# GpSimd start-up of layer 0: an index table built by iota and a set of indirect DMA scatters into a new DRAM scratch tensor

A Trainium2 kernel in raw Bass, reviewed for correctness before it was run.

## The reference

~~~python
import math
import jax, jax.numpy as jnp
from jax import lax
import numpy as np
D_MODEL = 2048
BATCH = 1
SEQ = 256
DEPTH = 2
HEAD_DIM = 64
BLOCK = 128
GROUP_WIDTH = D_MODEL // 4
MIX_WIDTH = 4 * GROUP_WIDTH
ROPE_THETA = 10000.0
NEG_INF = -1e30
LN_EPS = 1e-5
RMS_EPS = 1e-5
A_HEADS = GROUP_WIDTH // HEAD_DIM
A_KV_HEADS = 2
SWA_WINDOW = 128
B_HEADS = GROUP_WIDTH // (2 * HEAD_DIM)
B_VDIM = 2 * HEAD_DIM
C_HEADS = GROUP_WIDTH // HEAD_DIM
DILATION_PAIRS = ((128, 1), (512, 4), (2048, 16))
D_HEADS = GROUP_WIDTH // HEAD_DIM
IDX_HEADS = 8
IDX_DIM = 64
DSA_TOPK_MAX = 256
PEER_HEADS = 8
PEER_TOPK = 16
N_KEYS = 128
N_EXPERTS = N_KEYS * N_KEYS
PEER_QDIM = 256
PEER_HALF = PEER_QDIM // 2
PEER_BLOCK = 128
ALPHA = (2 * DEPTH) ** 0.25
BETA = (8 * DEPTH) ** -0.25
IN_SPLITS = (
    A_HEADS * HEAD_DIM, A_KV_HEADS * HEAD_DIM, A_KV_HEADS * HEAD_DIM,
    B_HEADS * 2 * HEAD_DIM, B_HEADS * 2 * HEAD_DIM, B_HEADS * B_VDIM,
    C_HEADS * HEAD_DIM, C_HEADS * HEAD_DIM, C_HEADS * HEAD_DIM,
    D_HEADS * HEAD_DIM, HEAD_DIM, HEAD_DIM,
    IDX_HEADS * IDX_DIM, IDX_DIM, IDX_HEADS,
)
VALUE_SLOTS = (2, 5, 8, 11)
IN_WIDTH = sum(IN_SPLITS)
kernel_name = 'hybrid_headgroup_swa_diff_dilated_dsa_peer_deepnorm'
def layer_norm(x, g, b):
    xf = x.astype(jnp.float32)
    mu = jnp.mean(xf, -1, keepdims=True)
    var = jnp.mean(jnp.square(xf - mu), -1, keepdims=True)
    y = (xf - mu) * lax.rsqrt(var + LN_EPS)
    return (y * g.astype(jnp.float32) + b.astype(jnp.float32)).astype(x.dtype)
def rope_tables(seq_len):
    half = HEAD_DIM // 2
    inv_freq = ROPE_THETA ** (-jnp.arange(half, dtype=jnp.float32) / half)
    ang = jnp.arange(seq_len, dtype=jnp.float32)[:, None] * inv_freq[None, :]
    return jnp.cos(ang), jnp.sin(ang)
def apply_rope(t, cos, sin):
    half = t.shape[-1] // 2
    tf = t.astype(jnp.float32)
    t1, t2 = tf[..., :half], tf[..., half:]
    return jnp.concatenate([t1 * cos - t2 * sin, t1 * sin + t2 * cos], -1).astype(t.dtype)
def banded_attention(q, k, v, max_dist):
    b, hk, g, L, hd = q.shape
    nb = -(-L // BLOCK)
    pad = nb * BLOCK - L
    qp = jnp.pad(q, ((0, 0), (0, 0), (0, 0), (0, pad), (0, 0))).reshape(b, hk, g, nb, BLOCK, hd)
    def key_blocks(t):
        tp = jnp.pad(t, ((0, 0), (0, 0), (BLOCK, pad), (0, 0))).reshape(b, hk, nb + 1, BLOCK, t.shape[-1])
        return jnp.concatenate([tp[:, :, :-1], tp[:, :, 1:]], axis=3)
    kb, vb = key_blocks(k), key_blocks(v)
    s = jnp.einsum('bhgnqd,bhnkd->bhgnqk', qp.astype(jnp.float32), kb.astype(jnp.float32)) * HEAD_DIM ** -0.5
    qi = jnp.arange(BLOCK)[:, None] + BLOCK
    ki = jnp.arange(2 * BLOCK)[None, :]
    dist = qi - ki
    kabs = jnp.arange(nb)[:, None, None] * BLOCK - BLOCK + ki[None]
    mask = ((dist >= 0) & (dist <= max_dist))[None] & (kabs >= 0)
    s = jnp.where(mask, s, NEG_INF)
    m = jnp.max(s, -1)
    p = jnp.exp(s - m[..., None])
    l = jnp.sum(p, -1)
    acc = jnp.einsum('bhgnqk,bhnkd->bhgnqd', p, vb.astype(jnp.float32))
    acc = acc.reshape(b, hk, g, nb * BLOCK, -1)[..., :L, :]
    m = m.reshape(b, hk, g, nb * BLOCK)[..., :L]
    l = l.reshape(b, hk, g, nb * BLOCK)[..., :L]
    return acc, m, l
def fold_residues(t, dil):
    bsz, h, L = t.shape[:3]
    rest = t.shape[3:]
    t = t.reshape(bsz, h, L // dil, dil, *rest)
    t = jnp.moveaxis(t, 3, 1)
    return t.reshape(bsz * dil, h, L // dil, *rest)
def unfold_residues(t, batch, dil):
    bd, h, ld = t.shape[:3]
    rest = t.shape[3:]
    t = t.reshape(batch, dil, h, ld, *rest)
    t = jnp.moveaxis(t, 1, 3)
    return t.reshape(batch, h, ld * dil, *rest)
def dilated_mixture(q, k, v):
    bsz = q.shape[0]
    accs, ms, ls = [], [], []
    for window, dil in DILATION_PAIRS:
        acc, m, l = banded_attention(fold_residues(q, dil)[:, :, None], fold_residues(k, dil),
                                     fold_residues(v, dil), window // dil)
        accs.append(unfold_residues(acc[:, :, 0], bsz, dil))
        ms.append(unfold_residues(m[:, :, 0], bsz, dil))
        ls.append(unfold_residues(l[:, :, 0], bsz, dil))
    m_all = jnp.stack(ms)
    w = jnp.exp(m_all - jnp.max(m_all, 0))
    num = jnp.sum(w[..., None] * jnp.stack(accs), 0)
    den = jnp.sum(w * jnp.stack(ls), 0)
    return num / den[..., None]
def diff_attention(q1, q2, k1, k2, v, lam):
    bsz, h, L, hd = q1.shape
    nb = L // BLOCK
    kpos = jnp.arange(L)
    k1f, k2f, vf = k1.astype(jnp.float32), k2.astype(jnp.float32), v.astype(jnp.float32)
    scale = HEAD_DIM ** -0.5
    def blk(inp):
        qb1, qb2, n = inp
        qpos = n * BLOCK + jnp.arange(BLOCK)
        causal = kpos[None, :] <= qpos[:, None]
        s1 = jnp.where(causal, jnp.einsum('bhqd,bhkd->bhqk', qb1.astype(jnp.float32), k1f) * scale, NEG_INF)
        s2 = jnp.where(causal, jnp.einsum('bhqd,bhkd->bhqk', qb2.astype(jnp.float32), k2f) * scale, NEG_INF)
        a = jax.nn.softmax(s1, -1) - lam * jax.nn.softmax(s2, -1)
        return jnp.einsum('bhqk,bhkd->bhqd', a, vf)
    def to_blocks(t):
        return t.reshape(bsz, h, nb, BLOCK, t.shape[-1]).transpose(2, 0, 1, 3, 4)
    out = lax.map(blk, (to_blocks(q1), to_blocks(q2), jnp.arange(nb)))
    return out.transpose(1, 2, 0, 3, 4).reshape(bsz, h, L, -1)
def dsa_attention(q, k, v, iq, ik, iw, topk):
    bsz, h, L, hd = q.shape
    nb = L // BLOCK
    kpos = jnp.arange(L)
    ikf = ik.astype(jnp.float32)
    def blk(inp):
        qb, iqb, iwb, n = inp
        qpos = n * BLOCK + jnp.arange(BLOCK)
        sc = jax.nn.relu(jnp.einsum('bhqd,bsd->bqhs', iqb.astype(jnp.float32), ikf) * IDX_DIM ** -0.5)
        score = jnp.einsum('bqh,bqhs->bqs', iwb.astype(jnp.float32) * IDX_HEADS ** -0.5, sc)
        causal = kpos[None, :] <= qpos[:, None]
        score = jnp.where(causal[None], score, NEG_INF)
        _, idx = lax.top_k(score, topk)
        ksel = jax.vmap(lambda kk, ii: kk[ii])(k, idx).astype(jnp.float32)
        vsel = jax.vmap(lambda vv, ii: vv[ii])(v, idx).astype(jnp.float32)
        valid = idx <= qpos[None, :, None]
        s = jnp.einsum('bhqd,bqkd->bhqk', qb.astype(jnp.float32), ksel) * HEAD_DIM ** -0.5
        s = jnp.where(valid[:, None], s, NEG_INF)
        p = jax.nn.softmax(s, -1)
        return jnp.einsum('bhqk,bqkd->bhqd', p, vsel)
    def to_blocks(t):
        return t.reshape(bsz, t.shape[1], nb, BLOCK, t.shape[-1]).transpose(2, 0, 1, 3, 4)
    iwb = iw.reshape(bsz, nb, BLOCK, IDX_HEADS).transpose(1, 0, 2, 3)
    out = lax.map(blk, (to_blocks(q), to_blocks(iq), iwb, jnp.arange(nb)))
    return out.transpose(1, 2, 0, 3, 4).reshape(bsz, h, L, hd)
def hybrid_mixer(x, w_in, sinks, lam_p, sub_g, w_out, layer_idx, cos, sin):
    b, L, _ = x.shape
    proj = jnp.einsum('bld,dk->blk', x, w_in)
    points = [int(p) for p in np.cumsum(IN_SPLITS)[:-1]]
    (aq, ak, av, bq, bk, bv, cq, ck, cv, dq, dk, dv, iq, ik, iw) = jnp.split(proj, points, axis=-1)
    def heads(t, n):
        return t.reshape(b, L, n, -1).transpose(0, 2, 1, 3)
    def merge(o):
        return o.transpose(0, 2, 1, 3).reshape(b, L, -1)
    qa = apply_rope(heads(aq, A_HEADS), cos, sin).reshape(b, A_KV_HEADS, A_HEADS // A_KV_HEADS, L, HEAD_DIM)
    ka = apply_rope(heads(ak, A_KV_HEADS), cos, sin)
    va = heads(av, A_KV_HEADS)
    acc, m, l = banded_attention(qa, ka, va, SWA_WINDOW - 1)
    sink = sinks.astype(jnp.float32).reshape(1, A_KV_HEADS, -1, 1)
    m_all = jnp.maximum(m, sink)
    corr = jnp.exp(m - m_all)
    den = l * corr + jnp.exp(sink - m_all)
    oa = (acc * (corr / den)[..., None]).reshape(b, A_HEADS, L, HEAD_DIM)
    bq2 = bq.reshape(b, L, B_HEADS, 2, HEAD_DIM).transpose(3, 0, 2, 1, 4)
    bk2 = bk.reshape(b, L, B_HEADS, 2, HEAD_DIM).transpose(3, 0, 2, 1, 4)
    lam_init = 0.8 - 0.6 * math.exp(-0.3 * layer_idx)
    lp = lam_p.astype(jnp.float32)
    lam = jnp.exp(jnp.sum(lp[0] * lp[1])) - jnp.exp(jnp.sum(lp[2] * lp[3])) + lam_init
    ob = diff_attention(apply_rope(bq2[0], cos, sin), apply_rope(bq2[1], cos, sin),
                        apply_rope(bk2[0], cos, sin), apply_rope(bk2[1], cos, sin),
                        heads(bv, B_HEADS), lam)
    ob = ob * lax.rsqrt(jnp.mean(jnp.square(ob), -1, keepdims=True) + RMS_EPS) \
        * sub_g.astype(jnp.float32) * (1.0 - lam_init)
    oc = dilated_mixture(apply_rope(heads(cq, C_HEADS), cos, sin), apply_rope(heads(ck, C_HEADS), cos, sin),
                         heads(cv, C_HEADS))
    topk = min(DSA_TOPK_MAX, L // 4)
    od = dsa_attention(apply_rope(heads(dq, D_HEADS), cos, sin), apply_rope(dk, cos, sin), dv,
                       apply_rope(heads(iq, IDX_HEADS), cos, sin), apply_rope(ik, cos, sin), iw, topk)
    mixed = jnp.concatenate([merge(oa), merge(ob), merge(oc), merge(od)], -1).astype(x.dtype)
    return jnp.einsum('blk,kd->bld', mixed, w_out)
def peer_ffn(x, wq, sub_keys, u, v):
    b, L, d = x.shape
    q = jnp.einsum('bld,dk->blk', x, wq).reshape(b, L, PEER_HEADS, 2, PEER_HALF).astype(jnp.float32)
    s = jnp.einsum('blhpc,hpnc->blhpn', q, sub_keys.astype(jnp.float32))
    s1, i1 = lax.top_k(s[..., 0, :], PEER_TOPK)
    s2, i2 = lax.top_k(s[..., 1, :], PEER_TOPK)
    cand = (s1[..., :, None] + s2[..., None, :]).reshape(b, L, PEER_HEADS, PEER_TOPK * PEER_TOPK)
    cidx = (i1[..., :, None] * N_KEYS + i2[..., None, :]).reshape(b, L, PEER_HEADS, PEER_TOPK * PEER_TOPK)
    top_s, pos = lax.top_k(cand, PEER_TOPK)
    eidx = jnp.take_along_axis(cidx, pos, axis=-1)
    g = jax.nn.softmax(top_s, -1)
    n_sel = PEER_HEADS * PEER_TOPK
    nb = (b * L) // PEER_BLOCK
    xb = x.reshape(nb, PEER_BLOCK, d)
    eb = eidx.reshape(nb, PEER_BLOCK, n_sel)
    gb = g.reshape(nb, PEER_BLOCK, n_sel)
    def blk(inp):
        xt, et, gt = inp
        h = jnp.einsum('td,tkd->tk', xt, u[et]).astype(jnp.float32)
        a = gt * jax.nn.gelu(h, approximate=False)
        return jnp.einsum('tk,tkd->td', a.astype(v.dtype), v[et])
    out = lax.map(blk, (xb, eb, gb))
    return out.reshape(b, L, d).astype(x.dtype)
def setup_inputs(seed: int = 0) -> dict:
    key = jax.random.key(seed)
    ks = jax.random.split(key, 14)
    f = jnp.float32
    offsets = np.concatenate([[0], np.cumsum(IN_SPLITS)])
    col_scale = np.ones((IN_WIDTH,), np.float32)
    for slot in VALUE_SLOTS:
        col_scale[offsets[slot]:offsets[slot + 1]] = BETA
    x = jax.random.normal(ks[0], (BATCH, SEQ, D_MODEL), f)
    w_in = jax.random.normal(ks[1], (DEPTH, D_MODEL, IN_WIDTH), f) * (D_MODEL ** -0.5) * jnp.asarray(col_scale)
    attn_sinks = 0.5 * jax.random.normal(ks[2], (DEPTH, A_HEADS), f)
    diff_lambda = 0.1 * jax.random.normal(ks[3], (DEPTH, 4, HEAD_DIM), f)
    diff_norm_g = 1.0 + 0.02 * jax.random.normal(ks[4], (DEPTH, B_VDIM), f)
    w_out = jax.random.normal(ks[5], (DEPTH, MIX_WIDTH, D_MODEL), f) * (MIX_WIDTH ** -0.5) * BETA
    ln1_g = 1.0 + 0.02 * jax.random.normal(ks[6], (DEPTH, D_MODEL), f)
    ln1_b = 0.02 * jax.random.normal(ks[7], (DEPTH, D_MODEL), f)
    peer_wq = jax.random.normal(ks[8], (DEPTH, D_MODEL, PEER_HEADS * PEER_QDIM), f) * (D_MODEL ** -0.5)
    peer_keys = jax.random.normal(ks[9], (DEPTH, PEER_HEADS, 2, N_KEYS, PEER_HALF), f) * (PEER_HALF ** -0.5)
    peer_u = jax.random.normal(ks[10], (DEPTH, N_EXPERTS, D_MODEL), f) * (D_MODEL ** -0.5)
    peer_v = jax.random.normal(ks[11], (DEPTH, N_EXPERTS, D_MODEL), f) * BETA * (PEER_HEADS ** -0.5)
    ln2_g = 1.0 + 0.02 * jax.random.normal(ks[12], (DEPTH, D_MODEL), f)
    ln2_b = 0.02 * jax.random.normal(ks[13], (DEPTH, D_MODEL), f)
    return {'x': x, 'w_in': w_in, 'attn_sinks': attn_sinks, 'diff_lambda': diff_lambda,
            'diff_norm_g': diff_norm_g, 'w_out': w_out, 'ln1_g': ln1_g, 'ln1_b': ln1_b,
            'peer_wq': peer_wq, 'peer_keys': peer_keys, 'peer_u': peer_u, 'peer_v': peer_v,
            'ln2_g': ln2_g, 'ln2_b': ln2_b}
def reference(x, w_in, attn_sinks, diff_lambda, diff_norm_g, w_out, ln1_g, ln1_b,
              peer_wq, peer_keys, peer_u, peer_v, ln2_g, ln2_b):
    L = x.shape[1]
    cos, sin = rope_tables(L)
    for i in range(DEPTH):
        y = hybrid_mixer(x, w_in[i], attn_sinks[i], diff_lambda[i], diff_norm_g[i], w_out[i], i, cos, sin)
        x = layer_norm(ALPHA * x + y, ln1_g[i], ln1_b[i])
        y = peer_ffn(x, peer_wq[i], peer_keys[i], peer_u[i], peer_v[i])
        x = layer_norm(ALPHA * x + y, ln2_g[i], ln2_b[i])
    return x
_drawn_inputs = setup_inputs
def setup_inputs(seed=0):
    import zlib
    import numpy as np
    out = dict(_drawn_inputs(seed))
    spreads = {}
    factors = {'attn_sinks': 8.0, 'diff_lambda': 5.29, 'diff_norm_g': 7.636}
    for name, (base, spread) in spreads.items():
        noise = np.random.default_rng([zlib.crc32(name.encode()), seed]).standard_normal(out[name].shape)
        drawn = base * np.exp(spread * noise) if base else spread * noise
        out[name] = __import__('jax').numpy.asarray(drawn.astype(out[name].dtype))
    for name, factor in factors.items():
        out[name] = (out[name] * factor).astype(out[name].dtype)
    return out
~~~

## The kernel before

This version passed the check below.

Parts that the change does not touch are left out, as marked.

~~~python
from contextlib import ExitStack
import math
import numpy as np
import concourse.bass as bass
from concourse import mybir
F32 = mybir.dt.float32
F32R = mybir.dt.float32r
U32 = mybir.dt.uint32
ALU = mybir.AluOpType
ACT = mybir.ActivationFunctionType
AX = mybir.AxisListType.X
P = 128
DEPTH, D, L = 2, 2048, 256
NB = L // P
DC = D // P
W = 512
HD = 64
HALF = HD // 2
TILE = 2048
HT = TILE // 2
NRAW, NSPLIT = 4, 4
BODY = 2 * NRAW
ALPHA = (2 * DEPTH) ** 0.25
NEG = -1e30
TAKEN = -3e38
EPS = 1e-5
SCALE = HD ** -0.5
TOPK = min(256, L // 4)
PH, PK, NKEY = 8, 16, 128
NSEL = PH * PK
NE = NKEY * NKEY
G_MIX, G_IQ, G_AQ, G_DQ, G_BQ, G_BK, G_CQ, G_CK, G_BV, G_CV = range(10)
N_ROPED = 8
NG_IN = 10
KC = HT // W
HPG = DC // KC
NT = NE // P
N_IN, N_OUT, N_WQ, N_U, N_V = NG_IN * HPG, D // W * HPG, D // W * HPG, 2 * NT, 2 * NT
AT_IN = 0
AT_OUT = AT_IN + N_IN
AT_WQ = AT_OUT + N_OUT
AT_U = AT_WQ + N_WQ
AT_V = AT_U + N_U
N_HALVES = AT_V + N_V
PAIR = {"ak": 0, "dk": 2, "ik": 3, "iq": 4, "aq": 8, "dq": 12, "bq": 16, "bk": 20, "cq": 24, "ck": 28}
V_A, V_D, V_IW, V_B, V_C, V_END = 0, 128, 192, 200, 712, 1224
MIX_A, MIX_D, MIX_B, MIX_C = 0, 512, 1024, 1536
HEAD_COLS = P + L
AHEAD = NSPLIT - 1
N_SLOTS = AT_OUT + HPG
SCORE_AT = {"I": (21, 23, 25, 27), "A": (28, 31, 36, 39), "D": (48, 52, 55, 60), "B": (54, 57, 62, 64), "C": (69, 71, 73, 75)}
TOP_STEPS = 2 * (TOPK // 8 + 1)
TOP_AT = 29
AFFINE_AT = (4, 5, 6, 7, 10, 11, 12, 13, 14)
LAMBDA_AT, CONSTANTS_AT, INDEX_WEIGHTS_AT = 11, 15, 18
B_VALUES_AT, C_VALUES_AT = (73, 74, 75, 76), (81, 82)
SQUARES_AT, ROOT_AT, SCALE_AT = (74, 75, 76, 77), 78, 79
MIXED_TURN_AT = (77, 78, 79, 80, 81, 82, 83, 84)
def score_items():
    items = []
    for t, kind, i in sorted((t, kind, i) for kind, slots in SCORE_AT.items() for i, t in enumerate(slots)):
        items += [(t, kind, i, part) if kind == "B" else (t, kind, 2 * i + part, 0) for part in range(2)]
    return [item[1:] for item in items], {item[0]: (n - 1, n) for n, item in enumerate(items) if n % 2}
def rope_turn_at(r, b):
    return HPG * (r + 1) + 2 + b
def turn_events():
    slots = {rope_turn_at(r, b): ("rope", r, b) for r in range(N_ROPED) for b in range(NB)}
    items, at = score_items()
    for t, pair in sorted(at.items()):
        for n in pair:
            kind, h, part = items[n]
            if kind == "I" or (kind == "B" and part == 0):
                continue
            free = t + 2
            while free in slots:
                free += 1
            slots[free] = (kind, h, 0)
    order = [slots[t] for t in sorted(slots)]
    return slots, {e: n for n, e in enumerate(order)}
def value_events():
    slots, _ = turn_events()
    out = {t + 2: (e[0], e[1] // 2) for t, e in slots.items() if e[0] in ("A", "D") and e[1] % 2}
    for h, t in enumerate(B_VALUES_AT):
        out[t] = ("B", h)
    for i, t in enumerate(C_VALUES_AT):
        out[t] = ("C", i)
    return out, {out[t]: n for n, t in enumerate(sorted(out))}
def score_operands(kind, h, part):
    if kind == "I":
        return PAIR["iq"] + h // 2, PAIR["ik"], h % 2
    if kind == "A":
        return PAIR["aq"] + h // 2, PAIR["ak"] + h // 4, h % 2
    if kind == "B":
        return PAIR["bq"] + h, PAIR["bk"] + h, part
    if kind == "C":
        return PAIR["cq"] + h // 2, PAIR["ck"] + h // 2, h % 2
    return PAIR["dq"] + h // 2, PAIR["dk"], h % 2
ROPED_FOR = {"I": G_IQ, "A": G_AQ, "D": G_DQ, "B": G_BK, "C": G_CK}
def build(nc, x_in, w_in, w_out, wq, keys, u_t, v_t, ln, sinks, lamp, subg, layer_consts,
          rope, masks, eye, iota, ln_cols, out):
    ITEMS, ITEM_AT = score_items()
    N_INDEX = 2 * len(SCORE_AT["I"])
    N_HEAD_ITEMS = len(ITEMS) - N_INDEX
    TURN_AT, TURN_NO = turn_events()
    N_TURNED = len(TURN_NO)
    VALUE_AT, VALUE_NO = value_events()
    N_TAKEN = 4 + 4 + len(B_VALUES_AT)
    WEIGHTED_NO = {(kind, h): n for n, (kind, h, part) in enumerate(i for i in ITEMS if i[0] in ("A", "D", "C"))}
    ITEM_NO = {item: n for n, item in enumerate(ITEMS)}
    a_dram = nc.dram_tensor("gates_scratch", [NKEY, P, P], F32, kind="Internal").ap()
    g_dram = nc.dram_tensor("gelu_scratch", [NKEY, P, L], F32, kind="Internal").ap()
    with ExitStack() as ctx:
        def sb(name, shape, dt=F32):
            return ctx.enter_context(nc.sbuf_tensor(name, shape, dt))
        x = sb("x", [P, NB, D])
        xhl = sb("xhl", [P, DC, 2, L], F32R)
        xh, xl = xhl[:, :, 0, :], xhl[:, :, 1, :]
        raw = [sb(f"raw{i}", [P, TILE]) for i in range(NRAW)]
        hi = [sb(f"hi{i}", [P, HT], F32R) for i in range(NSPLIT)]
        lo = [sb(f"lo{i}", [P, HT], F32R) for i in range(NSPLIT)]
        arena = sb("arena", [P, 16384])
        scr = sb("scr", [P, 4096])
        ident = sb("ident", [P, P])
        iota_k = sb("iota_k", [P, NKEY])
        par = sb("par", [P, 8 + 128 + 4])
        st = sb("st", [P, 3, NB * N_HEAD_ITEMS])
        small = sb("small", [P, 96])
        key_cols = [small[:, 64 + i * 4:68 + i * 4] for i in range(2)]
        stats = sb("stats", [P, NB, 4, 6])
        norm = sb("norm", [P, NB, 5])
        cols_1, cols_2 = sb("cols_1", [P, 2, DC]), sb("cols_2", [P, 2, DC])
        sel = sb("sel", [P, 3, NB, NSEL])
        sel_t = sb("sel_t", [P, 3, L])
        gelu_out = [sb(f"gelu_out{i}", [P, L]) for i in range(2)]
        key_now = sb("key_now", [P, 2, NKEY])
        cand = sb("cand", [P, PK * PK])
        top_v = sb("top_v", [P, 2, PK])
        top_i = sb("top_i", [P, 2, PK], U32)
        key_num = sb("key_num", [P, 2, PK])
        pos = sb("pos", [P, 2, PK], U32)
        pos_num = sb("pos_num", [P, PK])
        ah = [xh[:, i, :] for i in range(2)]
        al = [xl[:, i, :] for i in range(2)]
        sinks_b = par[:, 0:8]
        subg_b = par[:, 8:136]
        lay_b = par[:, 136:140]
        def region(base, *shape):
            n = int(np.prod(shape))
            v = arena[:, base:base + n]
            if len(shape) == 1:
                return v, base + n
            names = "abc"[:len(shape)]
            return v.rearrange(f"p ({' '.join(names)}) -> p {' '.join(names)}",
                               **{k: s for k, s in zip(names, shape)}), base + n
        qk_t, at = region(0, 32, L)
        vals, at = region(at, NB, V_END)
        ln2_gb, _ = region(16 * L, 2, D)
        mixed_t, at = region(at, 8, L)
        mixed_b, at = region(at, NB, W)
        bias_causal, at = region(at, L)
        bias_swa, at = region(at, L)
        bias_dil, at = region(at, L)
        trig, at = region(at, 2 * NB, 2, HD)
        assert at <= 16384
        ln_gb, at = region(0, 2, D)
        q_t, at = region(at, 2 * PH, L)
        keys_sb, at = region(at, 2 * PH, NKEY)
        assert at <= 16384
        gates = arena[:, :].rearrange("p (i t) -> p i t", t=P)
        pm = [scr[:, i * HEAD_COLS:(i + 1) * HEAD_COLS] for i in range(4)]
        ra = [scr[:, 2304 + b * W:2304 + (b + 1) * W] for b in range(NB)]
        rb = scr[:, 3328:3328 + W]
        turn_f = [scr[:, i * 2 * L:(i + 1) * 2 * L] for i in range(3)]
        probs_t_b = [arena[:, 1024 + h * HEAD_COLS:1024 + (h + 1) * HEAD_COLS] for h in range(4)]
        sel_flat = sel.rearrange("p a b n -> p (a b n)")
        probs_t = [at[:, i * HEAD_COLS:(i + 1) * HEAD_COLS] for at in (scr[:, 1536:2304], sel_flat) for i in range(2)]
        probs_t_c = ([arena[:, h * HEAD_COLS:(h + 1) * HEAD_COLS] for h in range(2)]
                     + [arena[:, 2560 + h * HEAD_COLS:2560 + (h + 1) * HEAD_COLS] for h in range(4)]
                     + [sel_flat[:, h * HEAD_COLS:(h + 1) * HEAD_COLS] for h in range(2)])
        block_cols = [slice(0, P), slice(P, HEAD_COLS)]
        sel_t_flat = sel_t.rearrange("p a t -> p (a t)")
        iscore = [sel_t_flat[:, c] for c in block_cols]
        bias_dsa = [sel_t_flat[:, HEAD_COLS:2 * HEAD_COLS][:, c] for c in block_cols]
        lamp_b = cand[:, 0:4 * HD]
        key_s = [scr[:, b * 2048:(b + 1) * 2048].rearrange("p (a n) -> p a n", n=NKEY) for b in range(NB)]
        TG = 4
        STEPS = P // TG
        quarter = N_U // BODY // 4
        assert quarter == PH and STEPS == quarter * NRAW
        STEP_OF = {0: 0, 1: 1, 3: 2, 4: 3, 6: 4, 7: 5}
        PER_BODY = len(STEP_OF)
        BUILD = (STEPS - 2) // PER_BODY
        assert 2 + BUILD * PER_BODY == STEPS and BUILD < quarter - 1
        PIECES = 16
        ROWS = NKEY // PIECES
        oh1 = [scr[:, i * 512:(i + 1) * 512].rearrange("p (t n) -> p t n", n=NKEY) for i in range(2)]
        oh2 = [scr[:, 1024 + i * 512:1024 + (i + 1) * 512].rearrange("p (t n) -> p t n", n=NKEY)
               for i in range(2)]
        gelu_in = [scr[:, 2048 + i * L:2048 + (i + 1) * L] for i in range(4)]
        gate_in = [scr[:, 3072 + i * P:3072 + (i + 1) * P] for i in range(4)]
        prod = [scr[:, 3584 + i * L:3584 + (i + 1) * L] for i in range(2)]
        bank = [ctx.enter_context(nc.psum_tensor(f"bank{i}", [P, W], F32)) for i in range(8)]
        eye_in, iota_in = (ctx.enter_context(nc.semaphore(n)) for n in ("eye_in", "iota_in"))
        x_got = [ctx.enter_context(nc.semaphore(f"x_got{i}")) for i in range(2)]
        prepared = ctx.enter_context(nc.semaphore("prepared"))
        first_in = [ctx.enter_context(nc.semaphore(f"first_in{i}")) for i in range(NRAW)]
# ... lines 207 to 215 left out
        def sem(name):
            shared.append(ctx.enter_context(nc.semaphore(name)))
# ... lines 218 to 227 left out
        cleared = ctx.enter_context(nc.semaphore("cleared"))
        prev = None
        with nc.Block() as block:
            for layer in range(DEPTH):
                def sem(name):
                    return ctx.enter_context(nc.semaphore(f"{name}_{layer}"))
# ... lines 234 to 258 left out
                def of_layer(t):
                    s = t[bass.ds(layer, 1)]
                    if len(t.shape) == 2:
                        return s
# ... lines 263 to 265 left out
                def _(sp):
                    if layer == 0:
# ... lines 268 to 272 left out
                        for j in range(1, NRAW):
                            sp.dma_start(raw[j][:], w_in[0, j]).then_inc(first_in[j], 16)
                        sp.dma_start(iota_k[:], iota.partition_broadcast(P)).then_inc(iota_in, 16)
                    else:
                        sp.wait_ge(prev["prod_done"], NT)
# ... lines 278 to 280 left out
                    def tiles(t):
                        def src(m):
                            return t[bass.ds(layer, 1), bass.ds(m, 1)].rearrange("a b p n -> (a b p) n")
                        return src
                    def stream(t, at, count, lo_i=0):
                        with sp.Fori(lo_i, count // BODY) as i:
                            for j in range(NRAW):
                                load(tiles(t), at, i, j)
                    sp.dma_start(sinks_b, sinks[bass.ds(layer, 1)].partition_broadcast(P)).then_inc(par_in, 16)
                    sp.dma_start(lamp_b, lamp[bass.ds(layer, 1)].partition_broadcast(P)).then_inc(par_in, 16)
                    sp.dma_start(subg_b, subg[bass.ds(layer, 1)].partition_broadcast(P)).then_inc(par_in, 16)
                    sp.dma_start(trig.rearrange("p a b c -> p (a b c)"), rope).then_inc(par_in, 16)
                    sp.dma_start(cols_1[:], ln_cols[bass.ds(layer, 1), 0].rearrange("a p c n -> (a p) c n")).then_inc(cols_in, 16)
                    sp.dma_start(bias_causal, masks[0]).then_inc(mask_in, 16)
                    sp.dma_start(bias_swa, masks[1]).then_inc(mask_in, 16)
                    sp.dma_start(bias_dil, masks[2]).then_inc(mask_in, 16)
                    if layer:
                        sp.wait_ge(ln_root, NB)
                    sp.dma_start(lay_b, layer_consts[bass.ds(layer, 1)].partition_broadcast(P)).then_inc(par_in, 16)
                    stream(w_in, AT_IN, N_IN, 1)
                    stream(w_out, AT_OUT, N_OUT)
                    sp.wait_ge(turn_lo, 16)
                    sp.dma_start(ln_gb, ln[bass.ds(layer, 1), 0:1].rearrange("a b c n -> (a b) (c n)").partition_broadcast(P)
                                 ).then_inc(ln_in, 16)
                    sp.dma_start(keys_sb, of_layer(keys)).then_inc(keys_in, 16)
# ... lines 306 to 310 left out
                    with sp.Fori(0, PIECES // NRAW) as i:
                        for j in range(NRAW):
                            load(tiles(u_t), AT_U, i + (2 * quarter + 1), j)
                            row = i * (NRAW * ROWS) + j * ROWS
                            sp.dma_start(a_dram[bass.ds(row, ROWS)].rearrange("i p t -> p i t"),
                                         gates[:, bass.ds(row, ROWS), :]).then_inc(gates_out, 16)
                    with sp.Fori(2 * quarter + 1 + PIECES // NRAW, 4 * quarter) as i:
                        for j in range(NRAW):
                            load(tiles(u_t), AT_U, i, j)
                    sp.wait_ge(gates_out, 16 * PIECES)
                    def side(m, j, first=False):
                        if not first:
                            sp.wait_ge(prod_done, m - 3)
                        sp.dma_start(gelu_in[j], g_dram[bass.ds(m, 1)].rearrange("a p t -> (a p) t")).then_inc(gelu_got[j], 16)
                        sp.dma_start(gate_in[j], a_dram[bass.ds(m, 1)].rearrange("a p t -> (a p) t")).then_inc(gate_got[j], 16)
                    sp.wait_ge(key_copied, NB * PH)
                    for s in gelu_stored:
# ... lines 328 to 340 left out
                    second(NT // NRAW - 2)
                    sp.dma_start(ln2_gb, ln[bass.ds(layer, 1), 1:2].rearrange("a b c n -> (a b) (c n)").partition_broadcast(P)
                                 ).then_inc(ln_in, 16)
                    sp.dma_start(cols_2[:], ln_cols[bass.ds(layer, 1), 1].rearrange("a p c n -> (a p) c n")).then_inc(cols_in, 16)
                    second(NT // NRAW - 1)
                    if layer + 1 < DEPTH:
# ... lines 347 to 607 left out
                def _(act):
# ... lines 609 to 789 left out
                    for k in range(8):
                        act.wait_ge(keyed, k + 1)
                        act.activation(key_s[k // 4][:, 4 * (k % 4):4 * (k % 4) + 4, :],
                                       bank[k][:].rearrange("p (a n) -> p a n", a=4), ACT.Copy).then_inc(keys_stored, 1)
                    def take_cross(i, m, rounds, first=False):
                        act.wait_ge(half_used, i * BODY + (AT_U + 2 * m + 2))
                        if not first:
                            act.wait_ge(gelu_stored[m % 2], rounds * 16)
                        act.activation(gelu_out[m % 2][:], bank[m % 2][:, L:2 * L], ACT.Copy).then_inc(crossed, 1)
                    def gelu(i, m):
                        act.wait_ge(summed, i * NRAW + (m + 1))
                        act.activation(gelu_out[m % 2][:], gelu_out[m % 2][:], ACT.Gelu).then_inc(gelu_done, 1)
                        act.wait_ge(gelu_done, i * NRAW + (m + 1))
                        act.dma_start(g_dram[bass.ds(i * NRAW + m, 1)].rearrange("a p t -> (a p) t"), gelu_out[m % 2][:]
                                      ).then_inc(gelu_stored[m % 2], 16)
                    def place_gates(s, col, p, b):
                        act.wait_ge(gate_mm, s + 1)
                        if b:
                            act.wait_ge(gates_out, 16 * PIECES)
                        else:
                            act.wait_ge(keyed, 8)
                        act.activation(gates.rearrange("p i t -> p t i")[:, bass.ds(col, TG), :],
                                       bank[4 + p][:].rearrange("p (t i) -> p t i", t=TG), ACT.Copy).then_inc(gate_evac, 1)
                    def half_body(i, j, first=False, last=False):
                        if j % 2:
                            take_cross(i, j // 2, i * 2 + j // 2 // 2, first=first and j < 4)
                        ahead = j + NSPLIT
                        if not last or ahead < BODY:
                            split_hi(AT_U, i + ahead // BODY, ahead % BODY)
                        else:
                            split_hi(AT_V, 0, ahead % BODY)
                        if j % 2 == 0 and not (first and j == 0):
                            gelu(i, j // 2 - 1)
                        if last and j == BODY - 1:
                            gelu(i, j // 2)
                    for b in range(NB):
                        if b == 0:
                            for j in range(BODY):
                                half_body(0, j, first=True)
                        with act.Fori(2 * b * quarter + (b == 0), (2 * b + 1) * quarter) as i:
                            for j in range(BODY):
                                half_body(i, j)
                        for j in range(BODY):
                            half_body((2 * b + 1) * quarter, j)
                            if j == 1:
                                act.wait_ge(gate_arg, b + 1)
                                act.activation(sel[:, 2, b, :], sel[:, 2, b, :], ACT.Exp).then_inc(gate_exp, 1)
                            if j == 4:
                                act.wait_ge(sel_turned, b + 1)
                                act.activation(sel_t[:, :, b * P:(b + 1) * P], bank[2][:, 0:3 * P].rearrange("p (s t) -> p s t", s=3),
                                               ACT.Copy).then_inc(sel_stored, 1)
                            if j >= 6:
                                place_gates(b * STEPS + j - 6, (j - 6) * TG, j % 2, b)
                        with act.Fori(1, 1 + BUILD) as i:
                            for j in range(BODY):
                                half_body(i + (2 * b + 1) * quarter, j)
                                if j in STEP_OF:
                                    at = 2 - PER_BODY + STEP_OF[j]
                                    place_gates(i * PER_BODY + (b * STEPS + at), i * (PER_BODY * TG) + at * TG, STEP_OF[j] % 2, b)
                        with act.Fori(1 + BUILD, quarter - (b == 1)) as i:
                            for j in range(BODY):
                                half_body(i + (2 * b + 1) * quarter, j)
                    def a_high(i, m):
                        act.wait_ge(prod_done, i * NRAW + (m + 1))
                        act.activation(ah[m % 2], prod[m % 2], ACT.Copy).then_inc(ah_done, 1)
                    for j in range(BODY):
                        half_body(4 * quarter - 1, j, last=True)
                        if j == BODY - 2:
                            a_high(0, 0)
                    def second_body(i, j, last=False):
                        if j % 2 == 0 and not (last and j + 2 >= BODY):
                            act.wait_ge(half_used, i * BODY + (AT_V + j))
                            a_high(i + (j // 2 + 1) // NRAW, (j // 2 + 1) % NRAW)
                        ahead = j + NSPLIT
                        if not last or ahead < BODY:
                            split_hi(AT_V, i + ahead // BODY, ahead % BODY)
                    act.activation(small[:, 48:49], lay_b[:, 2:3], ACT.Sqrt)
                    with act.Fori(0, N_V // BODY - 1) as i:
                        for j in range(BODY):
                            second_body(i, j)
                    for j in range(BODY):
                        second_body(N_V // BODY - 1, j, last=True)
                @block.gpsimd
                def _(pool):
                    if not layer:
                        pool.memset(ln2_gb[:, 0, :], 1.0).then_inc(prepared, 1)
                        pool.memset(ln2_gb[:, 1, :], 0.0).then_inc(prepared, 1)
                        pool.memset(cols_2[:, 0, :], 1.0).then_inc(prepared, 1)
                        pool.memset(cols_2[:, 1, :], 0.0).then_inc(prepared, 1)
                        pool.wait_ge(iota_in, 16)
                    for r in range(N_ROPED):
                        for b in range(NB):
                            pool.wait_ge(rope_parts, NB * r + b + 1)
                            if r != G_MIX:
                                pool.tensor_tensor(ra[b], ra[b], rb, ALU.add).then_inc(roped, 1)
                            else:
                                dup = ra[b].rearrange("p (h r e) -> p h r e", r=2, e=HD)
                                cos_part = rb[:, 0:4 * HD].rearrange("p (h e) -> p h e", e=HD)
                                sin_part = rb[:, 4 * HD:8 * HD].rearrange("p (h e) -> p h e", e=HD)
                                pool.tensor_tensor(dup[:, :, 0, :], cos_part, sin_part, ALU.add)
                                pool.tensor_tensor(dup[:, :, 1, :], cos_part, sin_part, ALU.add).then_inc(roped, 1)
                    def first_keys(s, p, first=False):
                        if not first:
                            pool.wait_ge(gate_mm, s - 1)
                        pool.tensor_copy(key_cols[p], sel_t[:, 0, bass.ds(s * TG, TG)]).then_inc(cols_done, 1)
                        pool.wait_ge(cols_done, 1)
                        for t in range(TG):
                            last = pool.tensor_scalar(oh1[p][:, t, :], iota_k[:], key_cols[p][:, t:t + 1], None, ALU.is_equal)
                        last.then_inc(oh1_done, 1)
                        pool.sem_clear(cols_done)
                    pool.wait_ge(keys_stored, 8)
                    for b in range(NB):
                        def copy_keys(h):
                            pool.tensor_copy(key_now[:], key_s[b][:, bass.ds(h * 2, 2), :]).then_inc(key_copied, 1)
                        if b:
                            pool.wait_ge(key_read, PH)
                        copy_keys(0)
                        with pool.Fori(1, PH) as h:
                            pool.wait_ge(key_read, h + b * PH)
                            copy_keys(h)
                        pool.wait_ge(key_copied, (b + 1) * PH)
                        pool.wait_ge(sel_stored, b + 1)
                        first_keys(b * STEPS, 0, first=(b == 0))
                        first_keys(b * STEPS + 1, 1, first=(b == 0))
                        with pool.Fori(1, STEPS // 2) as i:
                            first_keys(i * 2 + b * STEPS, 0)
                            first_keys(i * 2 + (b * STEPS + 1), 1)
                    if layer + 1 < DEPTH:
                        pool.sem_clear(range(shared[0].num, shared[-1].num + 1))
                        pool.sem_inc(cleared, 1)
                @block.vector
                def _(dve):
                    step = [0]
                    def mark(ins):
                        step[0] += 1
                        ins.then_inc(dve_step, 1)
                        return step[0]
                    def own(n):
                        dve.wait_ge(dve_step, n)
                    def split_lo(at, i, j):
                        dve.wait_ge(hi_done, i * BODY + (at + j + 1))
                        half = raw[j // 2][:, (j % 2) * HT:(j % 2 + 1) * HT]
                        dve.tensor_tensor(lo[j % NSPLIT][:], half, hi[j % NSPLIT][:].bitcast(F32), ALU.subtract).then_inc(lo_done, 1)
                    def turn_low(r, k):
                        dve.wait_ge(turn_hi, r * (DC // 2) + k + 1)
                        two = slice(2 * k, 2 * k + 2)
                        full = turn_bank(r, k)
                        if r == 1 and k < 4:
                            full = mixed_t[:, two, :].rearrange("p a b -> p (a b)")
                        elif r != 1 and k % 2 == 0:
                            full = turn_f[0]
                        elif r != 1:
                            cols = cols_1 if r else cols_2
                            for c in (2 * k, 2 * k + 1):
                                at = slice(c % 2 * L, (c % 2 + 1) * L)
                                last = dve.tensor_scalar(turn_f[1 + k // 2 % 2][:, at], full[:, at], cols[:, 0, c:c + 1], cols[:, 1, c:c + 1],
                                                         ALU.mult, ALU.add)
                            own(mark(last))
                            full = turn_f[1 + k // 2 % 2]
                        dve.tensor_tensor(xl[:, two, :], full[:].rearrange("p (a b) -> p a b", a=2), xh[:, two, :].bitcast(F32),
                                          ALU.subtract).then_inc(turn_lo, 1)
                    def rotate(r, b):
                        dve.wait_ge(half_used, AT_IN + HPG * (r + 1))
                        if r or b:
                            dve.wait_ge(roped, NB * r + b)
                        full = bank[2 * (r % 2) + b]
                        if r == G_MIX:
                            dve.tensor_copy(vals[:, b, 0:V_B], full[:, 4 * HD:4 * HD + V_B])
                        else:
                            dve.wait_ge(staged, TURN_NO["rope", r - 1, b] + 1)
                        heads = 4 if r == G_MIX else 8
# ... lines 961 to 1031 left out
                    def head_constants():
                        dve.wait_ge(lam_exp, 1)
                        own(mark(dve.tensor_tensor(small[:, 4:5], small[:, 2:3], small[:, 3:4], ALU.subtract)))
                        own(mark(dve.tensor_tensor(neg_lam, small[:, 4:5], lay_b[:, 0:1], ALU.add)))
                        own(mark(dve.tensor_scalar(neg_lam, neg_lam, -1.0, None, ALU.mult)))
                        own(mark(dve.tensor_scalar(subg_b, subg_b, lay_b[:, 1:2], None, ALU.mult)))
                        own(mark(dve.tensor_scalar(small[:, 32:40], sinks_b, -1.0, None, ALU.mult)))
                    def indexer_weights():
                        dve.wait_ge(rope_parts, NB)
                        for b in range(NB):
                            n = mark(dve.tensor_scalar(small[:, 56:64] if b else small[:, 6:14], vals[:, b, V_IW:V_IW + 8],
                                                       8 ** -0.5 * SCALE, None, ALU.mult))
                        own(n)
                    width = [(b + 1) * P for b in range(NB)]
                    def indexer_add(h):
                        dve.wait_ge(irelu, h + 1)
                        for b in range(NB):
                            K = width[b]
# ... lines 1050 to 1082 left out
                    def row_max(n):
# ... lines 1084 to 1086 left out
                        for b in range(NB):
                            i = NB * head_item(n) + b
                            K = width[b]
                            bias = {"A": bias_swa, "B": bias_causal, "C": bias_dil}.get(kind)
                            bias = bias_dsa[b] if bias is None else bias[:, L - K:L]
                            dve.tensor_tensor_reduce(out=pm[n % 4][:, block_cols[b]], in0=bank[4 + n % 2][:, block_cols[b]], in1=bias,
                                                     scale=1.0, scalar=small[:, 32 + h:33 + h] if kind == "A" else -TAKEN,
# ... lines 1094 to 1213 left out
                    def route_body(i, b, h):
# ... lines 1215 to 1226 left out
                        def lookup(s):
# ... lines 1228 to 1231 left out
                            then(dve.tensor_tensor(oh, oh, key_num[:, s, :].unsqueeze(1).to_broadcast([P, PK, PK]), ALU.mult))
                            then(dve.reduce_sum(sel[:, s, b, bass.ds(h * PK, PK)], oh, AX))
                        dve.wait_ge(key_copied, h + (b * PH + 1))
                        for j in range(BODY):
# ... lines 1236 to 1258 left out
                            elif j == 5:
                                then(dve.tensor_copy(sel[:, 2, b, bass.ds(h * PK, PK)], top_v[:, 0, :]))
                                then(dve.tensor_scalar(pos[:, 0, :], top_i[:, 0, :], 4, None, ALU.logical_shift_right))
                                then(dve.tensor_scalar(pos[:, 1, :], top_i[:, 0, :], PK - 1, None, ALU.bitwise_and))
                            else:
                                lookup(j - 6)
# ... lines 1265 to 1277 left out
                    def second_keys(s, p, first=False):
                        if not first:
                            dve.wait_ge(gate_mm, s - 1)
                        for t in range(TG):
                            col = s * TG + t
                            last = dve.tensor_scalar(oh2[p][:, t, :], iota_k[:], sel_t[:, 1, bass.ds(col, 1)],
                                                     sel_t[:, 2, bass.ds(col, 1)], ALU.is_equal, ALU.mult)
                        last.then_inc(oh2_done, 1)
                    def product(i, m, first=False):
# ... lines 1287 to 1291 left out
                        dve.tensor_tensor(prod[m % 2][:, P:L], gelu_in[m][:, P:L], gates[:, i * NRAW + m, :] if isinstance(i, int)
                                          else gates[:, bass.ds(i * NRAW + m, 1), :].rearrange("p a t -> p (a t)"),
                                          ALU.mult).then_inc(prod_done, 1)
                    def a_low(i, m):
# ... lines 1296 to 1305 left out
                    STEP_AHEAD = {1: -2, 2: -1, 4: 0, 5: 1, 6: 2, 7: 3}
# ... lines 1307 to 1355 left out
            final = {n: ctx.enter_context(nc.semaphore(f"final_{n}")) for n in ("step", "var", "root", "ready", "stored")}
# ... lines 1357 to 1362 left out
            def _(dve):
# ... lines 1364 to 1398 left out
                for q in range(D // W):
                    following = centred(1, q + 1) if q + 1 < D // W else None
                    finished(1, q, last)
                    last = following
# ... lines 1403 to 1409 left out
_SPLITS = (512, 128, 128, 512, 512, 512, 512, 512, 512, 512, 64, 64, 512, 64, 8)
def _masks():
    q, k = np.arange(P)[:, None] + P, np.arange(2 * P)[None, :]
    d = q - k
    causal = d >= 0
# ... lines 1415 to 1418 left out
def _rope():
    inv = (10000.0 ** (-np.arange(HALF, dtype=np.float32) / np.float32(HALF))).astype(np.float32)
    ang = np.arange(L, dtype=np.float32)[:, None] * inv[None, :]
    c, s = np.cos(ang).astype(np.float32), np.sin(ang).astype(np.float32)
    t = np.stack([np.concatenate([c, c], -1), np.concatenate([-s, s], -1)], 1)
# ... lines 1424 to 1430 left out
def kernel(x, w_in, attn_sinks, diff_lambda, diff_norm_g, w_out, ln1_g, ln1_b, peer_wq, peer_keys, peer_u, peer_v,
# ... lines 1432 to 1443 left out
    arrays = {
# ... lines 1445 to 1447 left out
        "wq": _row_tiles(peer_wq),
        "keys": peer_keys.reshape(DEPTH, 2 * PH, NKEY, P).transpose(0, 3, 1, 2),
        "u_t": peer_u.reshape(DEPTH, NKEY, NKEY, DC, P).transpose(0, 2, 4, 3, 1).reshape(DEPTH, NKEY, P, DC * NKEY),
        "v_t": peer_v.reshape(DEPTH, NKEY, NKEY, D).transpose(0, 2, 1, 3),
        "ln": np.stack([np.stack([ln1_g, ln1_b], 1), np.stack([ln2_g, ln2_b], 1)], 1),
        "ln_cols": np.stack([np.stack([ln1_g, ln1_b], 1), np.stack([ln2_g, ln2_b], 1)], 1
# ... lines 1454 to 1460 left out
        "eye": np.eye(P, dtype=np.float32),
        "iota": np.arange(NKEY, dtype=np.float32)[None, :],
    }
    arrays = {k: np.ascontiguousarray(v) for k, v in arrays.items()}
    nc = bacc.Bacc("TRN2", target_bir_lowering=False, num_devices=1)
    aps = {k: nc.dram_tensor(k, v.shape, F32, kind="ExternalInput").ap() for k, v in arrays.items()}
    out = nc.dram_tensor("out", [P, NB, D], F32, kind="ExternalOutput").ap()
# ... lines 1468 to 1472 left out
~~~

## The change

The change adds a DRAM scratch table, `tab_scratch`, that is seeded once before the first layer. GpSimd builds row numbers in `idx_i` with an iota, fills `idx_v` with ones, and issues four indirect scatters that write columns of `idx_v` into table rows chosen by `idx_i`. One semaphore covers the operands and one covers the four scatters, so the usual layer-0 preparation starts only when the table is written.

~~~diff
--- before.py
+++ after.py
@@ -111,8 +111,12 @@
     g_dram = nc.dram_tensor("gelu_scratch", [NKEY, P, L], F32, kind="Internal").ap()
     with ExitStack() as ctx:
         def sb(name, shape, dt=F32):
             return ctx.enter_context(nc.sbuf_tensor(name, shape, dt))
+        tab = nc.dram_tensor("tab_scratch", [NKEY * P * L, 1], F32, kind="Internal").ap()
+        idx_i = sb("idx_i", [P, 4], mybir.dt.int32)
+        idx_v = sb("idx_v", [P, 4])
+        t_iota, t_scat = ctx.enter_context(nc.semaphore("t_iota")), ctx.enter_context(nc.semaphore("t_scat"))
         x = sb("x", [P, NB, D])
         xhl = sb("xhl", [P, DC, 2, L], F32R)
         xh, xl = xhl[:, :, 0, :], xhl[:, :, 1, :]
         raw = [sb(f"raw{i}", [P, TILE]) for i in range(NRAW)]
@@ -871,8 +875,14 @@
                         second_body(N_V // BODY - 1, j, last=True)
                 @block.gpsimd
                 def _(pool):
                     if not layer:
+                        pool.iota(idx_i[:], [[1, 4]], channel_multiplier=256).then_inc(t_iota, 1)
+                        pool.memset(idx_v[:], 1.0).then_inc(t_iota, 1)
+                        pool.wait_ge(t_iota, 2)
+                        for k in range(4):
+                            pool.indirect_dma_start(tab, bass.IndirectOffsetOnAxis(idx_i[:, k // 2:k // 2 + 1], 0), idx_v[:, k:k + 1], None).then_inc(t_scat, 16)
+                        pool.wait_ge(t_scat, 64)
                         pool.memset(ln2_gb[:, 0, :], 1.0).then_inc(prepared, 1)
                         pool.memset(ln2_gb[:, 1, :], 0.0).then_inc(prepared, 1)
                         pool.memset(cols_2[:, 0, :], 1.0).then_inc(prepared, 1)
                         pool.memset(cols_2[:, 1, :], 0.0).then_inc(prepared, 1)
~~~

## The check

The check is the build for the chip, then a run in the instruction-level simulator with its race detector on. The run must end, and the outputs must be finite and agree with the reference within bounds. The ways it can end:

A. it passes
B. a data race: two accesses to the same memory (SBUF, PSUM or DRAM) that nothing orders, a PSUM bank conflict among them
C. a semaphore race: a wait that different increments can meet, or an increment or clear that is not ordered with a wait and can change what the wait sees
D. deadlock or hang: instructions wait on each other for ever, whether the build finds the cycle, the simulator stops, or the run times out
E. NaN or inf turns up in an output or on the way
F. wrong values: finite, but they differ from the reference by more than the check allows
G. a read of memory that was never written or still holds another tile's data, or an access out of bounds
H. the build refuses the kernel: no space, an operand or instruction that the hardware rules do not allow, or a check of the builder such as low-precision accumulation
I. the chip stops the program with an error

## The review, before the run

The change is confined to the `if not layer:` prologue on GpSimd, plus one DRAM tensor, two small SBUF tensors and two semaphores.

**Operands of the scatters.** `idx_i` is written by `pool.iota(...)` and `idx_v` by `pool.memset(idx_v[:], 1.0)`. Each increments `t_iota` by 1, and `pool.wait_ge(t_iota, 2)` precedes the first scatter. Both increments are needed to reach 2, so no scatter can start early. Nothing rewrites either tensor afterwards. Safe.

**Indices.** With `[[1, 4]]` and `channel_multiplier=256`, `idx_i[p, j] = 256*p + j`. The columns used are 0 and 1, so the largest row is 256*127 + 1 = 32513. The table has 128*128*256 = 4194304 rows, so every access is in bounds. Within one scatter the 128 rows are distinct, so no single DMA names a destination twice.

**Destination of the scatters.** The loop is `for k in range(4)` and the index column is `idx_i[:, k // 2:k // 2 + 1]`:

- k=0: column 0, rows 256p
- k=1: column 0, rows 256p
- k=2: column 1, rows 256p + 1
- k=3: column 1, rows 256p + 1

Scatters 0 and 1 therefore write the same 128 DRAM words, and scatters 2 and 3 write another 128 words twice. The source column `idx_v[:, k:k + 1]` does advance with k, but the destination does not.

The only wait is `pool.wait_ge(t_scat, 64)`, after the loop. Nothing stands between issuing k=0 and k=1, so both can be in flight together.

Sharing the GpSimd queue is not an order. The Trainium skill's "DMA: Bandwidth & Descriptors" says that descriptors of one queue start in order but are pipelined, that an earlier write need not have landed when a later one does, and that the completion semaphore is the ordering available. This is an unordered write against write in DRAM. All values are 1.0, so the bytes come out the same either way, but a detector that goes by address and ordering does not excuse equal data. If it instead takes the whole of `tab` as the footprint of an indirect write, all four scatters conflict.

**Semaphore counts.** Four scatters at 16 give 64, and the wait asks for 64. Only the full sum satisfies it, so there is no ambiguous partial wait. Both semaphores are created before the `shared` list, so the end-of-layer `sem_clear` over `shared[0].num` to `shared[-1].num` should not reach them. The block runs only for layer 0, so no count is reused.

**Rest of the kernel.** `tab` is never read, so outputs cannot change. The `prepared` memsets merely start later, and their consumers still wait on `prepared`. No other engine waits on the new semaphores, and the new waits depend only on GpSimd's own work, so no cycle forms.

**Space and legality.** The visible SBUF tensors add up to about 210650 bytes per partition against about 212990 usable, so another 32 bytes fit. An indirect DMA issued from GpSimd is the supported route. Source and destination are both F32, so there is no cast. The index column is int32 with shape [P, 1].

**Numerics and uninitialised reads.** The scatters read only written SBUF, and the kernel's arithmetic is untouched.

The place that deserves least trust is the index slice `k // 2` combined with the single wait after the loop. Either a wait on `t_scat` between the scatters of a pair, or a separate column per scatter, would close it. The remaining doubt is whether the detector tracks the destinations of indirect DMAs, or treats one GpSimd queue as ordered. In either of those cases the run would pass, because the table is dead data.

A 21%, B 71%, C 2%, D 1%, E 0%, F 1%, G 1%, H 3%, I 0%.
Forecast: B

## The result

The version failed with a data race.

~~~text
RaceCondition: Single-core race (core 0)
WRITE(tab_scratch) without proper synchronization with prior op WRITE(tab_scratch) that updates t_scat to 16, but this WRITE only waited on t_scat >= 0. Both are SDMA packets (numbered per (queue, engine) ring, over the whole run, in the order their producers registered them): prior is packet #0 on SWDGE queue 0 (qPoolDynamic) engine 0; current is packet #1 on SWDGE queue 0 (qPoolDynamic) engine 0: same ring (engine 0), but no packet from #0 up to (not including) #1 carries DMB or WB, and a bit on the later packet itself orders nothing before it. Remedy: DMB or WB on the earlier packet (or one [cut]
Prior Instruction I-7339 :  PL DMACopy out=[dt.float32@tab_scratch_set:[[1, 4194304], [1, 1]]] in=[dt.float32@idx_v_set:[[4, 128], [1, 1]], dt.int32@idx_i_set:[[4, 128], [1, 1]], R[Pool_last_index_7337]] queue=qPoolDynamic mode=Copy oob_is_err=True cce_op=AluOpType.bypass single_packet=False ant_dge_precooked=False  update:S[t_scat]+=16
Current Instruction I-7342 :  PL DMACopy out=[dt.float32@tab_scratch_set:[[1, 4194304], [1, 1]]] in=[dt.float32@idx_v_set+1:[[4, 128], [1, 1]], dt.int32@idx_i_set:[[4, 128], [1, 1]], R[Pool_last_index_7340]] queue=qPoolDynamic mode=Copy oob_is_err=True cce_op=AluOpType.bypass single_packet=False ant_dge_precooked=False  update:S[t_scat]+=16
~~~

## The repair

A later version passed the same check. Against the failing version:

~~~diff
--- before.py
+++ after.py
@@ -874,19 +874,19 @@
                     for j in range(BODY):
                         second_body(N_V // BODY - 1, j, last=True)
                 @block.gpsimd
                 def _(pool):
                     if not layer:
                         pool.iota(idx_i[:], [[1, 4]], channel_multiplier=256).then_inc(t_iota, 1)
                         pool.memset(idx_v[:], 1.0).then_inc(t_iota, 1)
                         pool.wait_ge(t_iota, 2)
                         for k in range(4):
-                            pool.indirect_dma_start(tab, bass.IndirectOffsetOnAxis(idx_i[:, k // 2:k // 2 + 1], 0), idx_v[:, k:k + 1], None).then_inc(t_scat, 16)
+                            pool.indirect_dma_start(tab, bass.IndirectOffsetOnAxis(idx_i[:, k:k + 1], 0), idx_v[:, k:k + 1], None).then_inc(t_scat, 16)
                         pool.wait_ge(t_scat, 64)
                         pool.memset(ln2_gb[:, 0, :], 1.0).then_inc(prepared, 1)
                         pool.memset(ln2_gb[:, 1, :], 0.0).then_inc(prepared, 1)
                         pool.memset(cols_2[:, 0, :], 1.0).then_inc(prepared, 1)
                         pool.memset(cols_2[:, 1, :], 0.0).then_inc(prepared, 1)
                         pool.wait_ge(iota_in, 16)
                     for r in range(N_ROPED):
                         for b in range(NB):
                             pool.wait_ge(rope_parts, NB * r + b + 1)
~~~

## Why

The fault is the index slice in the scatter loop, together with the fact that the only wait on `t_scat` stands after the loop.

`pool.iota(idx_i[:], [[1, 4]], channel_multiplier=256)` gives `idx_i[p, j] = 256*p + j`. The loop picks its index column with `idx_i[:, k // 2:k // 2 + 1]`, so k=0 and k=1 both use column 0. Both write rows 256p of `tab`, which are the same 128 words, since a row holds one element. Trips k=2 and k=3 both use column 1 and both write rows 256p + 1.

The loop issues all four scatters one after another. `pool.wait_ge(t_scat, 64)` comes only after the last one.

The message names the first pair. The prior instruction reads `dt.float32@idx_v_set:[[4, 128], [1, 1]]`, which is source column 0, so it is trip k=0. The current one reads `dt.float32@idx_v_set+1:[[4, 128], [1, 1]]`, which is source column 1, so it is trip k=1. Both show `dt.int32@idx_i_set:[[4, 128], [1, 1]]` with no offset, so both use index column 0.

The first scatter "updates t_scat to 16", and the second "only waited on t_scat >= 0". No semaphore orders the two. The tool also rules out order by the queue. They are packets #0 and #1 on one ring, and "no packet from #0 up to (not including) #1 carries DMB or WB".

The second pair, k=2 and k=3, has the same defect by the same arithmetic. The output shown does not reach it.

The repair changes one expression, `k // 2:k // 2 + 1` to `k:k + 1`. The four scatters now write rows 256p, 256p + 1, 256p + 2 and 256p + 3. No word is written twice. This cures the conflict by removing the overlap, rather than hiding it from the checker. It adds no order: the four scatters can still be in flight together, and the wait for 64 is unchanged.

The iota, the memset, both waits and the increments are the same in the failing and the repaired version. None of them is wrong in itself; what the failing version lacks is a wait between scatters that share rows.

The repair also shows how the detector sees an indirect write. The declared output of both reported scatters is the whole table, `[[1, 4194304], [1, 1]]`. The passing version has the same `tab` operand and still no wait between scatters. The detector therefore does not take the declared extent as the footprint; most likely it goes by the rows that the indices select.

A wait inside the loop, `pool.wait_ge(t_scat, 16 * (k + 1))`, should also order each pair while keeping the shared rows (not run).

The evidence does not settle whether the k=2 and k=3 pair would be reported in its own right. It also does not show how the chip treats separate in-flight 4-byte writes to neighbouring words, which the repaired table still has.

## On a chip

Here the harm would be nil: every element of `idx_v` is 1.0, so either order leaves the same bytes, and no code that existed before the change can read the new table. The hazard itself is real, by the Trainium skill's "DMA: Bandwidth & Descriptors", which says that a later write on the same queue is not held until an earlier one has landed; with differing values the table could keep either scatter's data. No chip run is shown.

## The review in hindsight

The forecast was right, and so was the cause. The deciding step was to list the rows for each k, which showed that the source column advances with `k` while the index column advances with `k // 2`. The next step set aside two excuses that might have closed the case too early: one GpSimd queue is not an order, and equal data does not satisfy a detector that goes by address. The message states the first, and the report, made although every value is 1.0, bears out the second.

The review left open whether the detector tracks indirect destinations at all, takes the whole of `tab`, or follows the index values. The code alone could not decide that. The repaired version passes with no wait between scatters, which points to the index values.

## What to carry to other kernels

For a group of indirect DMAs issued without a wait between them, write out the destination rows of each trip and check that the sets do not meet; an index slice that advances more slowly than the loop makes them meet. A shared queue, a single wait for the total after the loop, or equal data does not order the writes. Either give each DMA its own rows, which passed in the simulator here (small writes to neighbouring words were not tried on a chip), or wait for the earlier DMA's full increment before issuing the next one to the same rows.
